# A change to a kernel

A Trainium2 kernel in Tile for eight cores. Each change is traced through the code before it is run; then its result is given, and at the end why.

## The inputs

From the reference program:

~~~python
D_MODEL = 1024
BATCH = 1
SEQ = 2048
DEPTH = 1
CTX_LEN = 256
GRID_W = 64
N_MIXERS = 4
BRANCH_W = D_MODEL // 2
MIX_W = N_MIXERS * BRANCH_W
HEAD_DIM = 64
N_HEADS_A = BRANCH_W // HEAD_DIM
A_CONV = 4
RG_C = 8.0
B_CONV = 3
C_CONV = 31
POOL_WINDOWS = (2, 4, 8, 16)
POOL_GROUP = BRANCH_W // len(POOL_WINDOWS)
N_IN_SLOTS = 11
IN_W = N_IN_SLOTS * BRANCH_W
RMS_EPS = 1e-6
LN_EPS = 1e-5
kernel_name = "hybrid_parallel_group_flow_backbone"
_drawn_inputs = setup_float32
def setup_float32(seed: int = 0) -> dict:
    key = jax.random.key(0)
    ks = jax.random.split(key, 26)
    f32 = jnp.float32
    nrm = lambda k, shape, s: jax.random.normal(k, shape, f32) * s
    u = jax.random.uniform(ks[12], (DEPTH, 2, BRANCH_W), f32, minval=0.9, maxval=0.999)
    pa = u ** (1.0 / RG_C)
    a_lam = jnp.log(pa) - jnp.log1p(-pa)
    return {
        "x": nrm(ks[0], (BATCH, SEQ, D_MODEL), 1.0),
        "c": nrm(ks[1], (BATCH, D_MODEL), 1.0),
        "ctx": nrm(ks[2], (BATCH, CTX_LEN, D_MODEL), 1.0),
        "c_ctx": nrm(ks[3], (D_MODEL,), 1.0),
        "mod_w": nrm(ks[4], (DEPTH, D_MODEL, 3 * D_MODEL), 0.5 * D_MODEL ** -0.5),
        "mod_b": nrm(ks[5], (DEPTH, 3 * D_MODEL), 0.02),
        "norm_g": 1.0 + nrm(ks[6], (DEPTH, D_MODEL), 0.05),
        "w_in": nrm(ks[7], (DEPTH, D_MODEL, IN_W), D_MODEL ** -0.5),
        "w_out": nrm(ks[8], (DEPTH, MIX_W, D_MODEL), MIX_W ** -0.5),
        "a_conv": nrm(ks[9], (DEPTH, 2, A_CONV, BRANCH_W), A_CONV ** -0.5),
        "a_wr": nrm(ks[10], (DEPTH, 2, N_HEADS_A, HEAD_DIM, HEAD_DIM), HEAD_DIM ** -0.5),
        "a_br": nrm(ks[11], (DEPTH, 2, BRANCH_W), 0.1),
        "a_wi": nrm(ks[13], (DEPTH, 2, N_HEADS_A, HEAD_DIM, HEAD_DIM), HEAD_DIM ** -0.5),
        "a_bi": nrm(ks[14], (DEPTH, 2, BRANCH_W), 0.1),
        "a_lam": a_lam,
        "b_conv": nrm(ks[15], (DEPTH, B_CONV, BRANCH_W), B_CONV ** -0.5),
        "c_conv": nrm(ks[16], (DEPTH, C_CONV, BRANCH_W), C_CONV ** -0.5),
        "c_ln_g": 1.0 + nrm(ks[17], (DEPTH, BRANCH_W), 0.05),
        "c_ln_b": nrm(ks[18], (DEPTH, BRANCH_W), 0.02),
        "c_pw": nrm(ks[19], (DEPTH, BRANCH_W, BRANCH_W), BRANCH_W ** -0.5),
        "c_pw_b": nrm(ks[20], (DEPTH, BRANCH_W), 0.02),
        "d_w": nrm(ks[21], (DEPTH, len(POOL_WINDOWS), POOL_GROUP, POOL_GROUP), POOL_GROUP ** -0.5),
        "d_b": nrm(ks[22], (DEPTH, len(POOL_WINDOWS), POOL_GROUP), 0.02),
        "d_scale": 1.0 + nrm(ks[23], (DEPTH, BRANCH_W), 0.1),
        "final_g": 1.0 + nrm(ks[24], (D_MODEL,), 0.05),
    }
def setup_float32(seed=0):
    import zlib
    import numpy as np
    out = dict(_drawn_inputs(seed))
    spreads = {}
    factors = {'ctx': 200.0,
     'a_br': 8.0,
     'a_bi': 5.6,
     'c_ln_g': 22.802,
     'c_ln_b': 55.519,
     'c_pw_b': 41.663,
     'd_b': 8.0,
     'd_scale': 6.321,
     'c_ctx': 2.73}
    for name, (base, spread) in spreads.items():
        noise = np.random.default_rng([zlib.crc32(name.encode()), seed]).standard_normal(out[name].shape)
        drawn = base * np.exp(spread * noise) if base else spread * noise
        out[name] = __import__('jax').numpy.asarray(drawn.astype(out[name].dtype))
    for name, factor in factors.items():
        out[name] = (out[name] * factor).astype(out[name].dtype)
    return out
def setup_inputs():
    return {k: jnp.asarray(v).astype(jnp.bfloat16) for k, v in setup_float32(0).items()}
~~~

## The kernel

This version passes the check below. Parts that the changes do not touch are left out, as marked.

~~~python
import numpy as np
from concourse import mybir
import concourse.bass as bass
from concourse.libnrt import PhysicalAddress, get_dma_mask_from_physical, logical_to_physical_core_id
F32 = mybir.dt.float32
BF = mybir.dt.bfloat16
AF = mybir.ActivationFunctionType
ALU = mybir.AluOpType
ET = mybir.EngineType
GRP = [list(range(8))]
ALL8 = ("core_a", "core_b", "hbm")
W = 512
VA, ZA, BB, BC, BV, ZB, CA, CG, ZC, DV, ZD = range(11)
NP = 4
def input_shard_spec():
    return {
        "x": (None, ALL8, None),
        "ctx": (None, ALL8, None),
        "mod_w": (None, None, ALL8),
        "mod_b": (None, ALL8),
        "a_conv": (None, None, None, ALL8),
        "a_wr": (None, None, ALL8, None, None),
        "a_wi": (None, None, ALL8, None, None),
        "a_br": (None, None, ALL8),
        "a_bi": (None, None, ALL8),
        "a_lam": (None, None, ALL8),
        "b_conv": (None, None, ALL8),
        "c_conv": (None, None, ALL8),
    }
def _pool_inv_counts():
    m = np.zeros((4, 32, 64), np.float32)
    for g, w in enumerate((2, 4, 8, 16)):
        def cnt(n):
            i = np.arange(n)
            return np.clip(i + w // 2, 0, n) - np.clip(i - w // 2, 0, n)
        m[g] = 1.0 / (np.outer(cnt(32), cnt(64)) * 4.0 ** (3 - g))
    return m.reshape(4, 2048)
def kernel(tc, ins, outs):
    nc = tc.nc
    inv_dram = nc.inline_tensor(_pool_inv_counts(), name="pool_inv")
    pid = nc.partition_id()
    with (
        tc.sbuf_pool(name="main", bufs=1) as P,
        tc.sbuf_pool(name="rot", bufs=2) as R2,
        tc.psum_pool(name="ps", bufs=1) as PS,
    ):
        with tc.manual_schedule(engines={ET.PE, ET.Activation, ET.DVE, ET.Pool, ET.SP}):
            _body(tc, nc, ins, outs[0][0], inv_dram, pid, P, R2, PS)
def _body(tc, nc, ins, out, inv_dram, pid, P, R2, PS):
    V, S, G_, T_, SP = nc.vector, nc.scalar, nc.gpsimd, nc.tensor, nc.sync
    def ip(name, shape=(128, 512)):
        return PS.tile(list(shape), F32, name=name, tag="ip", bufs=4)
    def cvp(name, shape=(128, 512)):
        return PS.tile(list(shape), F32, name=name, tag="cv", bufs=4)
    mod_all = P.tile([128, 8, 3, 2], F32, name="mod_all")
    hAB = P.tile([128, 8 * 8 * 288], BF, name="hAB")
    hX = [hAB[:, 4096 * p:4096 * p + 4096].rearrange("p (a r k c) -> p a r k c", a=2, r=8, k=8) for p in range(NP)]
    hXc = hAB[:, 16384:18432].rearrange("p (r k c) -> p r k c", r=8, k=8)
    fin = hAB[:, 0:16384].rearrange("p (r t d) -> p r t d", r=8, t=2)
    x1r = P.tile([128, 8, 256], BF, name="x1r")
    x2r = P.tile([128, 8, 256], BF, name="x2r")
    x3r = P.tile([128, 8, 128], BF, name="x3r")
    xo = P.tile([128, 2, 1024], BF, name="xo")
    xin = ins["x"][0].rearrange("(t p) d -> p t d", p=128)
    SP.dma_start(out=xo[:], in_=xin)
    cv = P.tile([128, 2, 8], BF, name="cv")
    S.preload_act_table_set("silu_and_others")
    S.dma_start(out=cv[:, 0], in_=ins["c"][0].rearrange("(p k) -> p k", k=8))
    rowsA = P.tile([16, 128], BF, name="rowsA")
    V.memset(rowsA[:], 0.0)
    S.dma_start(out=cv[:, 1], in_=ins["c_ctx"][:].rearrange("(p k) -> p k", k=8))
    cx = P.tile([32, 1024], BF, name="cx", tag="cx")
    SP.dma_start(out=cx[:], in_=ins["ctx"][0])
    mw = P.tile([128, 8, 384], BF, name="mw", tag="t8")
    SP.dma_start(out=mw[:], in_=ins["mod_w"][0].rearrange("(p k) n -> p k n", k=8))
    SP.dma_start(out=rowsA[8:11, :], in_=ins["mod_b"][0].rearrange("(r c) -> r c", c=128))
    SP.dma_start(out=rowsA[0:8, :], in_=ins["norm_g"][0].rearrange("(r c) -> r c", c=128))
    SP.dma_start(out=rowsA[11:12, :].rearrange("o (d c) -> o d c", d=2), in_=ins["a_lam"][:])
    idf = P.tile([128, 128], F32, name="idf")
    G_.memset(idf[:], 0.0)
    G_.affine_select(out=idf[:], in_=idf[:], compare_op=ALU.not_equal, fill=1.0,
                     base=0, pattern=[[-1, 128]], channel_multiplier=1)
    rows = P.tile([64, 128], BF, name="rows")
    V.memset(rows[:], 0.0)
    rows2 = P.tile([32, 128], BF, name="rows2")
    V.memset(rows2[:], 0.0)
    ident = P.tile([128, 128], BF, name="ident")
    cst = P.tile([128, 2], F32, name="cst")
    V.memset(cst[:, 0:1], -0.5)
    ss = P.tile([128, 4], F32, name="ss")
    V.memset(ss[:], 1024.0)
    NX, CO, XO = 2320, 4, 268
    V2 = P.tile([128, NX], BF, name="V2", tag="V2")
    V.memset(V2[:, 0:XO], 0.0)
    V.memset(V2[:, XO + 2047:NX], 0.0)
    V.tensor_copy(ident[:], idf[:])
    wr = P.tile([128, 2, 128], BF, name="wr")
    V.memset(wr[:], 0.0)
    Gd = P.tile([128, 48, 32], BF, name="Gd")
    U = P.tile([64, 2080], BF, name="U", tag="U")
    G_.memset(Gd[:], 0.0)
    G_.memset(U[:, 0:16], 0.0)
    G_.memset(U[:, 2062:2080], 0.0)
    win = ins["w_in"][0].rearrange("(k p) (s c) -> p k s c", p=128, s=11)
    def load_w(name, slots, q):
        t = P.tile([128, 8, len(slots), 64], BF, name=name, tag=name)
        for i, sl in enumerate(slots):
            q.dma_start(out=t[:, :, i], in_=win[:, :, sl, bass.ds(pid * 64, 64)])
        return t
    wDA = load_w("wDA", (DV, ZD, ZA, VA), SP)
    coll = tc.collective(replica_groups=GRP, shared_outs=[t[:] for t in (mod_all, hAB, x1r, x2r, x3r)], sems=14)
    with coll as cc:
        s_mod, s_h0, s_h0b, s_h1, s_h2, s_h3, s_hc, s_x1, s_x2, s_x3, *s_fs = cc.sems
        s_f = [s_fs[0:2], s_fs[2:4]]
        s_ha, s_h = [s_h0, s_h0b], [None, s_h1, s_h2, s_h3]
        junkt = P.tile([128, 2, 1024], BF, name="junkt", tag="x1s")
        S.activation(junkt[:, 0], xo[:, 0], AF.Square, accum_out=ss[:, 0:1])
        V.scalar_tensor_tensor(out=junkt[:, 1], in0=xo[:, 1], scalar=1.0, in1=xo[:, 1],
                               op0=ALU.mult, op1=ALU.mult, accum_out=ss[:, 1:2])
        sc = P.tile([128, 8, 2], BF, name="sc")
        S.activation(sc[:].rearrange("p k v -> p v k"), cv[:], AF.Silu)
        S.activation(junkt[0:32, 0], cx[:], AF.Square, accum_out=ss[0:32, 2:3])
        rstd = P.tile([128, 4], F32, name="rstd")
        V.tensor_scalar(out=rstd[:, 0:2], in0=ss[:, 0:2], scalar1=1.0 / 1024, scalar2=1e-6, op0=ALU.mult, op1=ALU.add)
        G_.tensor_tensor(out=rstd[:, 0:2], in0=rstd[:, 0:2], in1=cst[:, 0:1].to_broadcast([128, 2]), op=ALU.pow)
        V.tensor_scalar(out=rstd[:, 2:3], in0=ss[:, 2:3], scalar1=1.0 / 1024, scalar2=1e-6, op0=ALU.mult, op1=ALU.add)
        G_.tensor_tensor(out=rstd[:, 2:3], in0=rstd[:, 2:3], in1=cst[:, 0:1], op=ALU.pow)
        dg = P.tile([128, 3, 128], BF, name="dg")
        for t in range(2):
            V.tensor_scalar_mul(dg[:, t], ident[:], rstd[:, t:t + 1])
        hT = P.tile([128, NP * 2, 8, 32], BF, name="hT", tag="hT")
        hC = P.tile([128, 8, 32], BF, name="hC", tag="hC")
        for q in range(4):
            tp = ip("tp", (128, 2, 256))
            for kk in range(2):
                k = 2 * q + kk
                for t in range(2):
                    T_.matmul(tp[:, kk, t * 128:(t + 1) * 128], lhsT=xo[:, t, k * 128:(k + 1) * 128],
                              rhs=dg[:, t], start=True, stop=True)
            (S.copy if q % 2 else V.tensor_copy)(hT[:, :, 2 * q:2 * q + 2].rearrange("p q k j -> p k q j"),
                                                 tp[:].rearrange("p k (q j) -> p k q j", j=32))
        pcp = cvp("pcp")
        T_.matmul(pcp[:, 0:16], lhsT=rowsA[:], rhs=ident[0:16, 0:16], start=True, stop=True)
        mps = cvp("mps")
        for m in range(3):
            for k in range(8):
                T_.matmul(mps[:, 2 * m:2 * m + 2], lhsT=mw[:, k, m * 128:(m + 1) * 128],
                          rhs=sc[:, k], start=k == 0, stop=k == 7)
        pcA = P.tile([128, 16], F32, name="pcA")
        V.tensor_copy(pcA[:], pcp[:, 0:16])
        mod = P.tile([128, 3, 2], F32, name="mod")
        V.tensor_tensor(out=mod[:], in0=mps[:, 0:6].rearrange("p (m v) -> p m v", v=2),
                        in1=pcA[:, 8:11].unsqueeze(2).to_broadcast([128, 3, 2]), op=ALU.add)
        cc.remote_dma_broadcast_einops(mod_all[:].rearrange("p r m v -> p r (m v)"),
                                       mod[:].rearrange("p m v -> p (m v)"),
# ... lines 156 to 165 left out
        cc.remote_dma_broadcast_einops(hXc, hC[:], remote_sem=s_hc, repeat="R p k c -> S p R k c")
        cc.wait_inc(s_mod, 16, acquire=[mod_all[:]])
        mq = mod_all[:].rearrange("p r m v -> p (r m) v")
        shift = mq[:, 0:8]
        gate = mq[:, 16:24, 0]
        gs = P.tile([128, 8, 2], F32, name="gs")
        V.scalar_tensor_tensor(out=gs[:], in0=mq[:, 8:16], scalar=1.0,
                               in1=pcA[:, 0:8].unsqueeze(2).to_broadcast([128, 8, 2]), op0=ALU.add, op1=ALU.mult)
        shb = P.tile([128, 8, 2], BF, name="shb")
        V.tensor_copy(shb[:], shift)
        bias = P.tile([128, 5, 2], F32, name="bias")
        wva = P.tile([128, 8, 64], BF, name="wva", tag="wva")
        def fold_bias(w, i0, n):
            bp = cvp("bp")
            for i in range(n):
                for k in range(8):
                    T_.matmul(bp[:, 2 * i:2 * i + 2], lhsT=w[:, k, 2 * i:2 * i + 2].rearrange("p s c -> p (s c)"),
                              rhs=shb[:, k], start=k == 0, stop=k == 7)
            V.tensor_copy(bias[:, i0:i0 + n].rearrange("p i v -> p (i v)"), bp[:, 0:2 * n])
        def fold_scale(w):
            for k in range(8):
                V.tensor_scalar_mul(w[:, k], w[:, k], gs[:, k, 0:1])
        fold_bias(wDA, 0, 2)
        V.tensor_tensor(out=wva[:], in0=wDA[:, :, 3], in1=gs[:, :, 1:2].to_broadcast([128, 8, 64]), op=ALU.mult)
        fold_scale(wDA)
        bD, bA, bC, bB1, bB2 = [bias[:, i, 0:1] for i in range(5)]
        LAMC = pcA[:, 11:12]
        spt = P.tile([128, 4], F32, name="spt")
# ... lines 194 to 199 left out
        V.tensor_scalar(out=spt[:, 1:2], in0=LAMC, scalar1=-1.0, scalar2=0.0, op0=ALU.mult, op1=ALU.max)
        V.tensor_scalar(out=sp4, in0=spt[:, 0:1], scalar1=spt[:, 1:2], scalar2=4.0, op0=ALU.add, op1=ALU.mult)
        V.tensor_scalar_mul(nsp4, sp4, -1.0)
        def rows_in(dst, src):
            SP.dma_start(out=dst, in_=src)
        rows_in(rows[20:21, :].rearrange("o (d c) -> o d c", d=2), ins["a_br"][:])
# ... lines 206 to 220 left out
        hold = P.tile([1, 2], BF, name="hold")
        SP.dma_start(out=hold[:], in_=hT[0:1, 7, 7, 30:32])
        wzc = P.tile([128, 8, 512], BF, name="wzc", tag="wo2")
        SP.dma_start(out=wzc[:], in_=ins["w_in"][0, :, ZC * W:(ZC + 1) * W].rearrange("(k p) c -> p k c", p=128))
# ... lines 225 to 231 left out
        inv = P.tile([128, 1024], F32, name="inv")
# ... lines 233 to 235 left out
        cpw = P.tile([128, 4, 512], BF, name="cpw")
        SP.dma_start(out=cpw[:], in_=ins["c_pw"][0].rearrange("(k p) e -> p k e", p=128))
        dw = P.tile([128, 4, 128], BF, name="dw")
        SP.dma_start(out=dw[:], in_=ins["d_w"][0].rearrange("g p e -> p g e"))
        fg = P.tile([128, 1024], BF, name="fg")
        SP.dma_start(out=fg[:], in_=ins["final_g"][:].unsqueeze(0).to_broadcast([128, 1024]))
        def seq(ap, p):
            return ap.rearrange("p (r q j) -> p r q j", q=4, j=64)[:, :, p]
        def proj(wt, i, p, a=None):
            ps = ip("ipj", (128, 8, 64))
            x = hX[p].rearrange("p a r k c -> p r k a c")
            for k in range(8):
                lw = wt[:, k, 2 * i:2 * i + 2].rearrange("p s c -> p (s c)")
                if a is None:
                    T_.matmul(ps[:].rearrange("p r (a c) -> p r a c", a=2), lhsT=lw, rhs=x[:, :, k],
                              start=k == 0, stop=k == 7)
                else:
                    T_.matmul(ps[:, :, 32 * a:32 * a + 32], lhsT=lw, rhs=x[:, :, k, a], start=k == 0, stop=k == 7)
            return ps
        V12 = P.tile([128, 2, 48, 32], F32, name="V12", tag="V12")
        dvb = P.tile([128, 16, 64], BF, name="dvb")
        x2s = P.tile([128, 8, 256], BF, name="x2s")
        x2f = x2s[:].rearrange("p s j -> p (s j)")
        sza = P.tile([64, 2048], BF, name="sza", tag="sza")
        def D_piece(p, a=None):
            ps = proj(wDA, 0, p, a)
            c = slice(0, 64) if a is None else slice(32 * a, 32 * a + 32)
            for e in range(2) if a is None else (a,):
                o = Gd[64 * e:64 * e + 64, 8:40].rearrange("p (r q) c -> p r q c", q=4)[:, :, p]
                S.copy(o, ps[0:64, :, 32 * e:32 * e + 32])
            S.activation(seq(x2f[64:128], p)[:, :, c], ps[64:128, :, c], AF.Silu, bias=bD[64:128])
        def A_piece(p, a=None):
            ps = proj(wDA, 1, p, a)
            c = slice(0, 64) if a is None else slice(32 * a, 32 * a + 32)
            S.activation(seq(sza[:], p)[:, :, c], ps[0:64, :, c], AF.Silu, bias=bA[0:64])
            V.tensor_scalar_add(seq(V2[64:128, XO:XO + 2048], p)[:, :, c], ps[64:128, :, c], bA[64:128])
            V.tensor_scalar_add(seq(V2[0:64, XO - 1:XO + 2047], p)[:, :, c], ps[64:128, :, c], bA[64:128])
        ones = P.tile([128, 128], BF, name="ones")
        V.memset(ones[:], 1.0)
        avg = P.tile([128, 128], BF, name="avg")
        V.memset(avg[:], 1.0 / 512)
        i64 = P.tile([128, 64], BF, name="i64")
        V.tensor_add(i64[:], idf[:, 0:64], idf[:, 64:128])
        i32 = P.tile([128, 32], BF, name="i32")
        V.tensor_add(i32[:], i64[:, 0:32], i64[:, 32:64])
        LNG, LNB, PWB, DB, DS, BCV = 64, 68, 72, 76, 80, 84
        BR, BI, ACV, CCV = 20, 21, 26, 30
        pc = P.tile([128, 96], F32, name="pc")
        hbr = P.tile([128, 2], F32, name="hbr")
        cA = P.tile([128, 4, 64], BF, name="cA")
        cC = P.tile([128, 16, 32], BF, name="cC")
        dgg = P.tile([128, 8, 128], BF, name="dgg", tag="uT")
        gbc = P.tile([128, 1024], BF, name="gbc")
        def gate_row():
            for hh in range(2):
                gp = cvp("gp")
                for k in range(4):
                    T_.matmul(gp[:, k * 128:(k + 1) * 128], lhsT=ones[:], rhs=dgg[:, hh * 4 + k], start=True, stop=True)
                S.copy(gbc[:, hh * 512:hh * 512 + 512], gp[:])
        def consts():
            pcq = cvp("pcq")
            T_.matmul(pcq[:, 0:64], lhsT=rows[:], rhs=ident[0:64, 0:64], start=True, stop=True)
            V.tensor_copy(pc[:, 0:64], pcq[:, 0:64])
            V.tensor_scalar_mul(hbr[:], pc[:, BR:BR + 2], 0.5)
            for j in range(4):
                V.tensor_scalar(out=cA[:, j], in0=i64[:], scalar1=pc[:, ACV + j:ACV + 1 + j], scalar2=0.5,
                                op0=ALU.mult, op1=ALU.mult)
        def consts_c():
            hcw = P.tile([128, 16], F32, name="hcw")
            V.tensor_scalar_mul(hcw[:], pc[:, CCV:CCV + 16], 0.5)
            V.tensor_tensor(out=cC[:], in0=i32[:].unsqueeze(1).to_broadcast([128, 16, 32]),
                            in1=hcw[:].unsqueeze(2).to_broadcast([128, 16, 32]), op=ALU.mult)
        H12 = P.tile([128, 2, 16, 80], F32, name="H12", tag="H12")
# ... lines 309 to 314 left out
        for p in range(NP):
            if p == 0:
                for a in range(2):
                    cc.wait_inc(s_ha[a], 16, acquire=[hX[0][:, a]])
                    D_piece(0, a)
                    A_piece(0, a)
            else:
                cc.wait_inc(s_h[p], 16, acquire=[hX[p]])
                D_piece(p)
                A_piece(p)
# ... lines 325 to 333 left out
        hbc = P.tile([128, 1], F32, name="hbc")
        V.tensor_scalar_mul(hbc[:], bC, 0.5)
        cc.wait_inc(s_hc, 16, acquire=[hXc])
        psc = cvp("psc", (128, 8, 32))
        for k in range(8):
# ... lines 339 to 343 left out
        szc = P.tile([128, 4, 256], BF, name="szc")
        def zc_own(h):
            zp = cvp("zp", (128, 2, 256))
            for m in range(2):
                for k in range(8):
                    T_.matmul(zp[:, m], lhsT=wzc[:, k, (2 * h + m) * 128:(2 * h + m + 1) * 128], rhs=hT[:, :, k],
                              start=k == 0, stop=k == 7)
            yield
            S.activation(szc[:, 2 * h:2 * h + 2], zp[:], AF.Silu)
            yield
        d1 = G_.snap((pid + 6) // 8)
        d2 = G_.snap(((pid + 4) // 8) * 2)
        d4 = G_.snap(((pid + 2) // 8) * 4)
        def step(dst, src, ax, lo, hi, d):
            n = hi - lo
            if d is None:
                a, b = slice(lo - 1, hi - 1), slice(lo, hi)
            else:
                a, b = bass.ds(lo - d, n), bass.ds(lo + d, n)
            if ax == 0:
                G_.tensor_add(dst[:, lo:hi], src[:, a], src[:, b])
            else:
                G_.tensor_add(dst[:, :, lo:hi], src[:, :, a], src[:, :, b])
        va_, vb_ = V12[:, 0], V12[:, 1]
        def pool_v():
            step(va_, Gd, 0, 1, 47, None)
            step(vb_, va_, 0, 2, 46, d1)
            step(va_, vb_, 0, 4, 44, d2)
            step(vb_, va_, 0, 8, 40, d4)
        def relayout(dst, src, c0):
            for rh in range(2):
                for ch in range(2):
                    SP.dma_start(out=dst[64 * rh:64 * rh + 64, :, c0 + 32 * ch:c0 + 32 + 32 * ch],
                                 in_=src[64 * ch:64 * ch + 64, 8 + 16 * rh:24 + 16 * rh, :])
        av = P.tile([128, 2304], F32, name="av", tag="av")
        bv = P.tile([128, 2304], BF, name="bv", tag="bv")
        tx = P.tile([128, 2, 2304], BF, name="tx", tag="tx")
        ti, xcb = tx[:, 0], tx[:, 1]
        yb = P.tile([128, 2304], BF, name="yb", tag="yb")
        chunks = [(0, 256, CO, 256)] + [(256 + 512 * j, 512, XO, 2048) for j in range(4)]
        def A_conv(i):
            j0, n, base, T = chunks[i]
            t0 = j0 if i == 0 else j0 - 256
            xp = cvp("xp")
            for s in range(2):
                c0 = base + t0 - 3 + 2 * s
                T_.matmul(xp[0:64, 0:n], lhsT=cA[:, s], rhs=V2[:, c0:c0 + n], start=s == 0, stop=s == 1)
                c0 = base + T - 1 - t0 + 2 * s
                T_.matmul(xp[64:128, 0:n], lhsT=cA[:, 2 + s], rhs=V2[:, c0:c0 - n:-1], start=s == 0, stop=s == 1)
            yield
            V.tensor_copy(xcb[:, j0:j0 + n], xp[:, 0:n])
            yield
        def A_gate(i):
            j0, n, base, T = chunks[i]
            js = slice(j0, j0 + n)
            rp = cvp("rp")
            T_.matmul(rp[:, 0:n], lhsT=wr[:, 0], rhs=xcb[:, js], start=True, stop=True)
            igp = cvp("igp")
            T_.matmul(igp[:, 0:n], lhsT=wr[:, 1], rhs=xcb[:, js], start=True, stop=True)
            yield
            S.activation(av[:, js], rp[:, 0:n], AF.Tanh, bias=hbr[:, 0:1])
            S.activation(ti[:, js], igp[:, 0:n], AF.Tanh, bias=hbr[:, 1:2])
            S.activation(bv[:, js], av[:, js], AF.Tanh, scale=sp4, bias=sp4)
            V.scalar_tensor_tensor(out=ti[:, js], in0=ti[:, js], scalar=1.0, in1=xcb[:, js], op0=ALU.add, op1=ALU.mult)
            yield
        a2s = {}
        def A_exp(i):
            j0, n, base, T = chunks[i]
            js = slice(j0, j0 + n)
            S.activation(av[:, js], av[:, js], AF.Exp, scale=nsp4, bias=nsp4)
            a2 = P.tile([128, 512], F32, name="a2", tag="a2", bufs=5)
            a2s[i] = a2
            S.activation(a2[:, 0:n], av[:, js], AF.Square)
            V.scalar_tensor_tensor(out=a2[:, 0:n], in0=a2[:, 0:n], scalar=1.0, in1=bv[:, js], op0=ALU.add, op1=ALU.mult)
        def A_sqrt(i):
            n = chunks[i][1]
            S.activation(a2s[i][:, 0:n], a2s[i][:, 0:n], AF.Sqrt)
        def A_scan(i):
            j0, n, base, T = chunks[i]
            js = slice(j0, j0 + n)
            V.tensor_mul(a2s[i][:, 0:n], a2s[i][:, 0:n], ti[:, js])
            V.tensor_tensor_scan(out=yb[:, js], data0=av[:, js], data1=a2s[i][:, 0:n],
                                 initial=0.0 if i == 0 else yb[:, j0 - 1:j0], op0=ALU.mult, op1=ALU.add)
        ys = yb[:, 256:2304]
        x1s = P.tile([128, 8, 256], BF, name="x1s", tag="x1s")
        x1f = x1s[:].rearrange("p s j -> p (s j)")
        def A_out(j):
            yp = cvp("yp")
            T_.matmul(yp[0:64], lhsT=ident[:, 0:64], rhs=ys[:, 512 * j:512 * j + 512], start=True, stop=False)
            c0 = 2047 - 512 * j
            rv = ys[:, c0:c0 - 512:-1] if c0 >= 512 else ys[:, c0::-1]
            T_.matmul(yp[0:64], lhsT=ident[:, 64:128], rhs=rv, start=False, stop=True)
            yield
            V.tensor_mul(x1f[0:64, 512 * j:512 * j + 512], yp[0:64], sza[:, 512 * j:512 * j + 512])
            yield
        def C_piece(p):
            ps = proj(wC, 0, p)
            yield
            tg = R2.tile([64, 8, 64], BF, name="tg")
            S.activation(tg[:], ps[64:128], AF.Tanh, scale=0.5, bias=hbc[64:128])
            V.tensor_scalar_add(tg[:], tg[:], 1.0)
            V.scalar_tensor_tensor(out=seq(U[:, 15:15 + 2048], p), in0=ps[0:64], scalar=bC[0:64], in1=tg[:],
                                   op0=ALU.add, op1=ALU.mult)
            yield
        U4 = P.tile([128, 2, 2076], BF, name="U4", tag="t8")
        x3s = P.tile([128, 8, 128], BF, name="x3s")
        def C_spread():
            for s in range(4):
                for g in range(2):
                    SP.dma_start(out=U4[s * 32:(s + 1) * 32, g], in_=U[g * 32:(g + 1) * 32, s:s + 2076])
        def C_conv(q):
            up = cvp("up", (128, 4, 128))
            for m in range(8):
                for h in range(2):
                    for g in range(2):
                        l0 = h * 64 + g * 32
                        c0 = q * 1024 + h * 128 + 4 * m
                        rhs = U4[:, g, c0:c0 + 896].rearrange("p (r j) -> p r j", j=128)[:, 0::2]
                        T_.matmul(up[l0:l0 + 32], lhsT=cC[:, g * 8 + m], rhs=rhs, start=m == 0, stop=m == 7,
                                  tile_position=(0, l0))
            S.copy(x3s[:, 4 * q:4 * q + 4], up[:])
        tbz = P.tile([128, 2, 8, 64], BF, name="tbz")
        def B1_piece(p):
            ps = proj(wB, 0, p)
            yield
            tb = R2.tile([64, 8, 64], BF, name="tb")
            V.tensor_scalar_add(tb[:], ps[64:128], bB1[64:128])
            V.scalar_tensor_tensor(out=seq(Pb[:, 1:2049], p), in0=ps[0:64], scalar=bB1[0:64], in1=tb[:],
                                   op0=ALU.add, op1=ALU.mult)
            yield
        def B_conv(j):
            bp = cvp("bp")
            for s in range(3):
                T_.matmul(bp[64:128], lhsT=cB[:, s], rhs=Pb[:, 512 * j + s:512 * j + s + 512],
                          start=s == 0, stop=s == 2, tile_position=(0, 64))
            S.copy(x1f[64:128, 512 * j:512 * j + 512], bp[64:128])
        def B2_piece(p):
            ps = proj(wB, 1, p)
            yield
            o = tbz[64:128, p % 2]
            S.activation(o, ps[0:64], AF.Silu, bias=bB2[0:64])
            V.scalar_tensor_tensor(out=o, in0=ps[64:128], scalar=bB2[64:128], in1=o, op0=ALU.add, op1=ALU.mult)
            V.tensor_mul(seq(x1f[64:128], p), seq(x1f[64:128], p), o)
            yield
        wod = ins["w_out"][0]
        wo = [None] * 4
        def load_wo(i, tag):
            wo[i] = P.tile([128, 4, 1024], BF, name="wo%d" % i, tag=tag)
            if i >= 2:
                SP.dma_start(out=wo[i][:], in_=wod[512 * i:512 * i + 512].rearrange("(k p) e -> p k e", p=128))
            else:
                for s in range(2):
                    SP.dma_start(out=wo[i][64 * s:64 * s + 64],
                                 in_=wod[512 * s + 256 * i:512 * s + 256 * i + 256].rearrange("(r c) e -> c r e", c=64))
        def gate_wo(i, e=V, bs=range(4)):
            for b in bs:
                e.tensor_mul(wo[i][:, b], wo[i][:, b], gbc[:])
        S.preload_act_table_set("exp_and_others")
        relayout(dvb, Gd, 0)
        pool_v()
        relayout(hb_, vb_, 8)
        step(ha_, hb_, 1, 1, 79, None)
        step(hb_, ha_, 1, 2, 78, d1)
        step(ha_, hb_, 1, 4, 76, d2)
        step(hb_, ha_, 1, 8, 72, d4)
        G_.tensor_mul(ha_[:, :, 8:72], hb_[:, :, 8:72], inv[:].rearrange("p (r c) -> p r c", c=64))
        for rh in range(2):
            l = slice(64 * rh, 64 * rh + 64)
            G_.tensor_tensor(out=x2f[0:64, 1024 * rh:1024 * rh + 1024].rearrange("p (r c) -> p r c", c=64),
                             in0=ha_[l, :, 8:72], in1=dvb[l], op=ALU.subtract)
        cp = [C_piece(p) for p in range(4)]
        av_ = [A_conv(i) for i in range(5)]
        ag = [A_gate(i) for i in range(5)]
        b1 = [B1_piece(p) for p in range(4)]
        b2 = [B2_piece(p) for p in range(4)]
        zo = [zc_own(h) for h in range(2)]
        ao = [A_out(j) for j in range(4)]
        Pb = P.tile([64, 2050], BF, name="Pb", tag="Pb")
        V.memset(Pb[:, 0:1], 0.0)
        V.memset(Pb[:, 2049:2050], 0.0)
        def run(*gens):
            for g in gens:
                next(g)
# ... lines 527 to 551 left out
        run(ag[4], b1[1])
        pcr = cvp("pcr")
        T_.matmul(pcr[:, 0:32], lhsT=rows2[:], rhs=ident[0:32, 0:32], start=True, stop=True)
        A_exp(3)
        A_exp(4)
        run(b1[2], b1[2])
        V.tensor_copy(pc[:, 64:96], pcr[:, 0:32])
        cB = P.tile([64, 3, 64], BF, name="cB")
        for j in range(3):
            V.tensor_scalar_mul(cB[:, j], i64[0:64], pc[0:64, BCV + j:BCV + 1 + j])
        for i in range(5):
            A_sqrt(i)
# ... lines 564 to 569 left out
        C_conv(1)
        cc.remote_dma_broadcast_einops(x2r[:], x2s[:], remote_sem=s_x2, rearrange="R p (S a) c -> S p (R a) c")
        cc.wait_inc(s_x2, 16, acquire=[x2r[:]])
        cc.remote_dma_broadcast_einops(x3r[:], x3s[:], remote_sem=s_x3, rearrange="R p (S a) c -> S p (R a) c")
        cc.wait_inc(s_x3, 16, acquire=[x3r[:]])
        run(zo[0], zo[1])
        A_scan(2)
        for j in range(4):
            B_conv(j)
        A_scan(3)
        run(zo[0], zo[1])
        A_scan(4)
        load_wo(3, "V12")
        uT = P.tile([128, 4, 256], BF, name="uT", tag="uT")
        x3v = x3r[:].rearrange("p (g e) t -> p g e t", e=2)
        for e in range(2):
            for h in range(2):
                SP.dma_start(out=uT[64 * e:64 * e + 64, :, h * 128:h * 128 + 128], in_=x3v[64 * h:64 * h + 64, :, e])
        pT = P.tile([128, 4, 256], BF, name="pT", tag="wC")
        szd = P.tile([128, 4, 256], BF, name="szd", tag="hT")
        x2v = x2r[:].rearrange("p (g e) t -> p g e t", e=2)
        for e in range(2):
            SP.dma_start(out=pT[64 * e:64 * e + 64], in_=x2v[0:64, :, e])
            SP.dma_start(out=szd[64 * e:64 * e + 64], in_=x2v[64:128, :, e])
        load_wo(2, "wo2")
        load_wo(0, "av")
        load_wo(1, "tx")
        gate_wo(3, G_)
        run(b2[0], b2[0])
        mp = cvp("mp")
        for k in range(4):
            T_.matmul(mp[:, 0:256], lhsT=avg[:], rhs=uT[:, k], start=k == 0, stop=k == 3)
        uc = P.tile([128, 4, 256], F32, name="uc", tag="U")
        V.tensor_tensor(out=uc[:], in0=uT[:], in1=mp[:, 0:256].unsqueeze(1).to_broadcast([128, 4, 256]), op=ALU.subtract)
        usq = P.tile([128, 4, 256], BF, name="usq", tag="cx")
        S.activation(usq[:], uc[:], AF.Square)
        run(b2[1], b2[1])
        run(ao[0], ao[1])
        vp = cvp("vp")
        for t in range(2):
            for k in range(4):
                T_.matmul(vp[:, t:t + 1], lhsT=usq[:, k, t * 128:t * 128 + 128], rhs=avg[:, 0:1], start=k == 0, stop=k == 3)
        lr = P.tile([128, 2], F32, name="lr")
        V.tensor_scalar_add(lr[:], vp[:, 0:2], 1e-5)
        G_.tensor_tensor(out=lr[:], in0=lr[:], in1=cst[:, 0:1].to_broadcast([128, 2]), op=ALU.pow)
        gate_wo(2, G_)
        run(ao[0], ao[1])
        onesf = P.tile([128, 128], F32, name="onesf", tag="hC")
        V.memset(onesf[:], 1.0)
        dbs = P.tile([128, 4], F32, name="dbs")
        V.tensor_mul(dbs[:], pc[:, DB:DB + 4], pc[:, DS:DS + 4])
        run(ao[2], ao[3])
        dgl = P.tile([128, 2, 128], F32, name="dgl", tag="wva")
        for t in range(2):
            V.tensor_scalar_mul(dgl[:, t], idf[:], lr[:, t:t + 1])
        run(ao[2], ao[3])
        run(b2[2])
        lb = cvp("lb")
        for t in range(2):
            T_.matmul(lb[:, t * 128:t * 128 + 128], lhsT=onesf[:], rhs=dgl[:, t], start=True, stop=True)
        run(b2[2])
        V.tensor_tensor(out=uc[:], in0=uc[:], in1=lb[:, 0:256].unsqueeze(1).to_broadcast([128, 4, 256]), op=ALU.mult)
        catD = P.tile([128, 4, 256], BF, name="catD", tag="sza")
        tqs = []
        for h in range(2):
            dp = cvp("dp", (128, 2, 256))
            for gg in range(2):
                g = 2 * h + gg
                T_.matmul(dp[:, gg], lhsT=dw[:, g], rhs=pT[:, g], start=True, stop=True)
            for gg in range(2):
                g = 2 * h + gg
                tq = P.tile([128, 256], BF, name="tq", tag="tq", bufs=4)
# ... lines 642 to 644 left out
        for g in range(4):
            V.tensor_mul(catD[:, g], tqs[g][:], szd[:, g])
        su = P.tile([128, 4, 256], BF, name="su", tag="uT")
        run(b2[3])
        for k in range(4):
            S.activation(su[:, k], uc[:, k], AF.Silu, scale=pc[:, LNG + k:LNG + 1 + k], bias=pc[:, LNB + k:LNB + 1 + k])
        cc.remote_dma_broadcast_einops(x1r[:], x1s[:], remote_sem=s_x1, rearrange="R p (S a) c -> S p (R a) c")
        cc.wait_inc(s_x1, 16, acquire=[x1r[:]])
        ops = {}
        for t in range(2):
            for dh in range(2):
                ops[t, dh] = ip("op")
                T_.matmul(ops[t, dh][:], lhsT=ident[:], rhs=xo[:, t, dh * 512:dh * 512 + 512], start=True, stop=False)
        def outp(t, dh, lhs, w, last=False):
            T_.matmul(ops[t, dh][:], lhsT=lhs[:, t * 128:t * 128 + 128], rhs=w[:, dh * 512:dh * 512 + 512],
                      start=False, stop=last)
        def out_d(t):
            for dh in range(2):
                for g in range(4):
                    outp(t, dh, catD[:, g], wo[3][:, g])
        def out_c(t):
            for dh in range(2):
                for g in range(4):
                    outp(t, dh, catC[:, g], wo[2][:, g])
        gate_wo(0)
        out_d(0)
        catC = P.tile([128, 4, 256], BF, name="catC", tag="cx")
        for m in range(4):
            yq = cvp("yq")
            for k in range(4):
                T_.matmul(yq[:, 0:256], lhsT=cpw[:, k, m * 128:(m + 1) * 128], rhs=su[:, k], start=k == 0, stop=k == 3)
            V.scalar_tensor_tensor(out=catC[:, m], in0=yq[:, 0:256], scalar=pc[:, PWB + m:PWB + 1 + m],
                                   in1=szc[:, m], op0=ALU.add, op1=ALU.mult)
        gate_wo(1)
        out_c(0)
        fo = P.tile([128, 2, 1024], BF, name="fo", tag="V2")
        j3 = P.tile([128, 2, 512], BF, name="j3", tag="dvb")
        fs = P.tile([128, 2, 4], F32, name="fs")
        for t in range(2):
            for dh in range(2):
                for r in range(8):
                    outp(t, dh, x1r[:, r], wo[r // 4][:, r % 4], last=r == 7)
                if t == 0 and dh == 1:
                    out_d(1)
                    out_c(1)
                S.activation(j3[:, dh], ops[t, dh][:], AF.Square, accum_out=fs[:, t, dh:dh + 1])
            V.tensor_add(fs[:, t, 2:3], fs[:, t, 0:1], fs[:, t, 1:2])
            V.tensor_scalar(out=fs[:, t, 2:3], in0=fs[:, t, 2:3], scalar1=1.0 / 1024, scalar2=1e-6,
                            op0=ALU.mult, op1=ALU.add)
            G_.tensor_tensor(out=fs[:, t, 3:4], in0=fs[:, t, 2:3], in1=cst[:, 0:1], op=ALU.pow)
            for dh in range(2):
                ds_ = slice(dh * 512, dh * 512 + 512)
                V.scalar_tensor_tensor(out=fo[:, t, ds_], in0=ops[t, dh][:], scalar=fs[:, t, 3:4], in1=fg[:, ds_],
                                       op0=ALU.mult, op1=ALU.mult)
            ov = out.rearrange("(r t p) d -> p r t d", t=2, p=128)
            for arm in tc.SwitchCoreId([ET.Pool, ET.SP], n=256):
                rank = arm.logical % 8
                if rank:
                    dst = logical_to_physical_core_id(arm.logical - rank, arm.node_id_4, trn_type="TRN2")
                    pa = PhysicalAddress.from_phys(dst)
                    for dh in range(2):
                        ds_ = slice(dh * 512, dh * 512 + 512)
                        cc.remote_dma(fin[:, rank, t, ds_], fo[:, t, ds_], remote_sem=s_f[t][dh], pid=pa.pnc,
                                      routing_id=pa.rid, dma_engine_mask=get_dma_mask_from_physical(arm.pa.phys, dst))
                else:
                    total = 0
                    for r in range(1, 8):
                        src = logical_to_physical_core_id(arm.logical + r, arm.node_id_4, trn_type="TRN2")
                        total += bin(get_dma_mask_from_physical(src, arm.pa.phys)).count("1")
                    SP.dma_start(out=ov[:, 0, t], in_=fo[:, t])
                    for dh in range(2):
                        ds_ = slice(dh * 512, dh * 512 + 512)
                        cc.wait_inc(s_f[t][dh], total, acquire=[fin[:, 1:8, t, ds_]])
                        SP.dma_start(out=ov[:, 1:8, t, ds_], in_=fin[:, 1:8, t, ds_])
~~~

## The check

Each version is built for the chip and then run in the instruction-level simulator with its race detector on. The run must end, and the outputs must be finite and agree with the reference within bounds. A version can fail by a data race, a semaphore race, a deadlock, NaN or inf, wrong values, a read of memory that it has not written, or a refusal by the build. The simulator fills memory that was never written with NaN and refuses most reads of bytes that still belong to an earlier tile. Tile gives a tile its slot at its first write; tiles of one tag take their slots in the order in which the code first writes them, while other ready work may be reordered; a deadlock over slots is found when the kernel is built.

## Change 1, to the kernel above

~~~diff
--- before.py
+++ after.py
@@ -56,7 +56,7 @@
     hAB = P.tile([128, 8 * 8 * 288], BF, name="hAB")
     hX = [hAB[:, 4096 * p:4096 * p + 4096].rearrange("p (a r k c) -> p a r k c", a=2, r=8, k=8) for p in range(NP)]
     hXc = hAB[:, 16384:18432].rearrange("p (r k c) -> p r k c", r=8, k=8)
-    fin = hAB[:, 0:16384].rearrange("p (r t d) -> p r t d", r=8, t=2)
+    fin = hAB[:, 0:16384].rearrange("p (r u d) -> p r u d", r=8, u=4)
     x1r = P.tile([128, 8, 256], BF, name="x1r")
     x2r = P.tile([128, 8, 256], BF, name="x2r")
     x3r = P.tile([128, 8, 128], BF, name="x3r")
@@ -87,6 +87,7 @@
     ident = P.tile([128, 128], BF, name="ident")
     cst = P.tile([128, 2], F32, name="cst")
     V.memset(cst[:, 0:1], -0.5)
+    V.memset(cst[:, 1:2], 512e-6)
     ss = P.tile([128, 4], F32, name="ss")
     V.memset(ss[:], 1024.0)
     NX, CO, XO = 2320, 4, 268
@@ -108,10 +109,10 @@
             q.dma_start(out=t[:, :, i], in_=win[:, :, sl, bass.ds(pid * 64, 64)])
         return t
     wDA = load_w("wDA", (DV, ZD, ZA, VA), SP)
-    coll = tc.collective(replica_groups=GRP, shared_outs=[t[:] for t in (mod_all, hAB, x1r, x2r, x3r)], sems=14)
+    coll = tc.collective(replica_groups=GRP, shared_outs=[t[:] for t in (mod_all, hAB, x1r, x2r, x3r)], sems=18)
     with coll as cc:
         s_mod, s_h0, s_h0b, s_h1, s_h2, s_h3, s_hc, s_x1, s_x2, s_x3, *s_fs = cc.sems
-        s_f = [s_fs[0:2], s_fs[2:4]]
+        s_f = [s_fs[0:2], s_fs[2:4], s_fs[4:6], s_fs[6:8]]
         s_ha, s_h = [s_h0, s_h0b], [None, s_h1, s_h2, s_h3]
         junkt = P.tile([128, 2, 1024], BF, name="junkt", tag="x1s")
         S.activation(junkt[:, 0], xo[:, 0], AF.Square, accum_out=ss[:, 0:1])
@@ -427,14 +428,21 @@
         ys = yb[:, 256:2304]
         x1s = P.tile([128, 8, 256], BF, name="x1s", tag="x1s")
         x1f = x1s[:].rearrange("p s j -> p (s j)")
-        def A_out(j):
+        def A_out(jp):
             yp = cvp("yp")
-            T_.matmul(yp[0:64], lhsT=ident[:, 0:64], rhs=ys[:, 512 * j:512 * j + 512], start=True, stop=False)
-            c0 = 2047 - 512 * j
-            rv = ys[:, c0:c0 - 512:-1] if c0 >= 512 else ys[:, c0::-1]
-            T_.matmul(yp[0:64], lhsT=ident[:, 64:128], rhs=rv, start=False, stop=True)
-            yield
-            V.tensor_mul(x1f[0:64, 512 * j:512 * j + 512], yp[0:64], sza[:, 512 * j:512 * j + 512])
+            for e in range(2):
+                c = 1024 * jp + 512 * e
+                T_.matmul(yp[64 * e:64 * e + 64], lhsT=ident[:, 0:64], rhs=ys[:, c:c + 512], start=True, stop=False,
+                          tile_position=(0, 64 * e))
+            for e in range(2):
+                c0 = 2047 - 1024 * jp - 512 * e
+                rv = ys[:, c0:c0 - 512:-1] if c0 >= 512 else ys[:, c0::-1]
+                T_.matmul(yp[64 * e:64 * e + 64], lhsT=ident[:, 64:128], rhs=rv, start=False, stop=True,
+                          tile_position=(0, 64 * e))
+            yield
+            for e in range(2):
+                c = 1024 * jp + 512 * e
+                V.tensor_mul(x1f[0:64, c:c + 512], yp[64 * e:64 * e + 64], sza[:, c:c + 512])
             yield
         def C_piece(p):
             ps = proj(wC, 0, p)
@@ -471,12 +479,16 @@
             V.scalar_tensor_tensor(out=seq(Pb[:, 1:2049], p), in0=ps[0:64], scalar=bB1[0:64], in1=tb[:],
                                    op0=ALU.add, op1=ALU.mult)
             yield
-        def B_conv(j):
+        def B_conv(jp):
             bp = cvp("bp")
             for s in range(3):
-                T_.matmul(bp[64:128], lhsT=cB[:, s], rhs=Pb[:, 512 * j + s:512 * j + s + 512],
-                          start=s == 0, stop=s == 2, tile_position=(0, 64))
-            S.copy(x1f[64:128, 512 * j:512 * j + 512], bp[64:128])
+                for e in range(2):
+                    c = 1024 * jp + 512 * e + s
+                    T_.matmul(bp[64 - 64 * e:128 - 64 * e], lhsT=cB[:, s], rhs=Pb[:, c:c + 512],
+                              start=s == 0, stop=s == 2, tile_position=(0, 64 - 64 * e))
+            for e in range(2):
+                c = 1024 * jp + 512 * e
+                S.copy(x1f[64:128, c:c + 512], bp[64 - 64 * e:128 - 64 * e])
         def B2_piece(p):
             ps = proj(wB, 1, p)
             yield
@@ -517,7 +529,7 @@
         b1 = [B1_piece(p) for p in range(4)]
         b2 = [B2_piece(p) for p in range(4)]
         zo = [zc_own(h) for h in range(2)]
-        ao = [A_out(j) for j in range(4)]
+        ao = [A_out(j) for j in range(2)]
         Pb = P.tile([64, 2050], BF, name="Pb", tag="Pb")
         V.memset(Pb[:, 0:1], 0.0)
         V.memset(Pb[:, 2049:2050], 0.0)
@@ -574,8 +586,8 @@
         cc.wait_inc(s_x3, 16, acquire=[x3r[:]])
         run(zo[0], zo[1])
         A_scan(2)
-        for j in range(4):
-            B_conv(j)
+        B_conv(0)
+        B_conv(1)
         A_scan(3)
         run(zo[0], zo[1])
         A_scan(4)
@@ -618,11 +630,9 @@
         V.memset(onesf[:], 1.0)
         dbs = P.tile([128, 4], F32, name="dbs")
         V.tensor_mul(dbs[:], pc[:, DB:DB + 4], pc[:, DS:DS + 4])
-        run(ao[2], ao[3])
         dgl = P.tile([128, 2, 128], F32, name="dgl", tag="wva")
         for t in range(2):
             V.tensor_scalar_mul(dgl[:, t], idf[:], lr[:, t:t + 1])
-        run(ao[2], ao[3])
         run(b2[2])
         lb = cvp("lb")
         for t in range(2):
@@ -650,22 +660,30 @@
             S.activation(su[:, k], uc[:, k], AF.Silu, scale=pc[:, LNG + k:LNG + 1 + k], bias=pc[:, LNB + k:LNB + 1 + k])
         cc.remote_dma_broadcast_einops(x1r[:], x1s[:], remote_sem=s_x1, rearrange="R p (S a) c -> S p (R a) c")
         cc.wait_inc(s_x1, 16, acquire=[x1r[:]])
-        ops = {}
-        for t in range(2):
-            for dh in range(2):
-                ops[t, dh] = ip("op")
-                T_.matmul(ops[t, dh][:], lhsT=ident[:], rhs=xo[:, t, dh * 512:dh * 512 + 512], start=True, stop=False)
-        def outp(t, dh, lhs, w, last=False):
-            T_.matmul(ops[t, dh][:], lhsT=lhs[:, t * 128:t * 128 + 128], rhs=w[:, dh * 512:dh * 512 + 512],
-                      start=False, stop=last)
+        ops = []
+        for u in range(4):
+            op = ip("op")
+            ops.append(op)
+            for h in range(2):
+                T_.matmul(op[64 * h:64 * h + 64], lhsT=ident[:, 64 * (u % 2):64 * (u % 2) + 64],
+                          rhs=xo[:, u // 2, h * 512:h * 512 + 512], start=True, stop=False, tile_position=(0, 64 * h))
+        def outp(u, lhs, w, last=False):
+            for h in range(2):
+                T_.matmul(ops[u][64 * h:64 * h + 64], lhsT=lhs[:, u * 64:u * 64 + 64], rhs=w[:, h * 512:h * 512 + 512],
+                          start=False, stop=last, tile_position=(0, 64 * h))
         def out_d(t):
-            for dh in range(2):
+            for u in (2 * t, 2 * t + 1):
                 for g in range(4):
-                    outp(t, dh, catD[:, g], wo[3][:, g])
+                    outp(u, catD[:, g], wo[3][:, g])
         def out_c(t):
-            for dh in range(2):
+            for u in (2 * t, 2 * t + 1):
                 for g in range(4):
-                    outp(t, dh, catC[:, g], wo[2][:, g])
+                    outp(u, catC[:, g], wo[2][:, g])
+        fgq = P.tile([128, 512], BF, name="fgq", tag="dvb")
+        pair = P.tile([128, 128], F32, name="pair", tag="V2")
+        for h in range(2):
+            V.tensor_scalar_mul(fgq[64 * h:64 * h + 64], fg[64 * h:64 * h + 64, 512 * h:512 * h + 512], 32.0)
+            V.tensor_add(pair[:, 64 * h:64 * h + 64], idf[:, 0:64], idf[:, 64:128])
         gate_wo(0)
         out_d(0)
         catC = P.tile([128, 4, 256], BF, name="catC", tag="cx")
@@ -677,42 +695,48 @@
                                    in1=szc[:, m], op0=ALU.add, op1=ALU.mult)
         gate_wo(1)
         out_c(0)
-        fo = P.tile([128, 2, 1024], BF, name="fo", tag="V2")
-        j3 = P.tile([128, 2, 512], BF, name="j3", tag="dvb")
-        fs = P.tile([128, 2, 4], F32, name="fs")
-        for t in range(2):
-            for dh in range(2):
-                for r in range(8):
-                    outp(t, dh, x1r[:, r], wo[r // 4][:, r % 4], last=r == 7)
-                if t == 0 and dh == 1:
-                    out_d(1)
-                    out_c(1)
-                S.activation(j3[:, dh], ops[t, dh][:], AF.Square, accum_out=fs[:, t, dh:dh + 1])
-            V.tensor_add(fs[:, t, 2:3], fs[:, t, 0:1], fs[:, t, 1:2])
-            V.tensor_scalar(out=fs[:, t, 2:3], in0=fs[:, t, 2:3], scalar1=1.0 / 1024, scalar2=1e-6,
-                            op0=ALU.mult, op1=ALU.add)
-            G_.tensor_tensor(out=fs[:, t, 3:4], in0=fs[:, t, 2:3], in1=cst[:, 0:1], op=ALU.pow)
-            for dh in range(2):
-                ds_ = slice(dh * 512, dh * 512 + 512)
-                V.scalar_tensor_tensor(out=fo[:, t, ds_], in0=ops[t, dh][:], scalar=fs[:, t, 3:4], in1=fg[:, ds_],
-                                       op0=ALU.mult, op1=ALU.mult)
-            ov = out.rearrange("(r t p) d -> p r t d", t=2, p=128)
+        j3 = P.tile([128, 512], BF, name="j3", tag="bv")
+        fs = P.tile([128, 4, 2], F32, name="fs")
+        ov = out.rearrange("(r u t) (h d) -> u h t r d", u=4, t=64, h=2)
+        def finish(u):
+            sp_ = cvp("sp")
+            T_.matmul(sp_[:, 0:1], lhsT=pair[:], rhs=cst[:, 1:2], start=True, stop=False)
+            S.activation(j3[:], ops[u][:], AF.Square, accum_out=fs[:, u, 0:1])
+            yield
+            T_.matmul(sp_[:, 0:1], lhsT=pair[:], rhs=fs[:, u, 0:1], start=False, stop=True)
+            V.tensor_copy(fs[:, u, 1:2], sp_[:, 0:1])
+            G_.tensor_tensor(out=fs[:, u, 1:2], in0=fs[:, u, 1:2], in1=cst[:, 0:1], op=ALU.pow)
+            V.scalar_tensor_tensor(out=fin[:, 0, u], in0=ops[u][:], scalar=fs[:, u, 1:2], in1=fgq[:],
+                                   op0=ALU.mult, op1=ALU.mult)
             for arm in tc.SwitchCoreId([ET.Pool, ET.SP], n=256):
                 rank = arm.logical % 8
                 if rank:
                     dst = logical_to_physical_core_id(arm.logical - rank, arm.node_id_4, trn_type="TRN2")
                     pa = PhysicalAddress.from_phys(dst)
-                    for dh in range(2):
-                        ds_ = slice(dh * 512, dh * 512 + 512)
-                        cc.remote_dma(fin[:, rank, t, ds_], fo[:, t, ds_], remote_sem=s_f[t][dh], pid=pa.pnc,
-                                      routing_id=pa.rid, dma_engine_mask=get_dma_mask_from_physical(arm.pa.phys, dst))
+                    cc.remote_dma(fin[:, rank, u], fin[:, 0, u], remote_sem=s_f[u][rank // 4], pid=pa.pnc,
+                                  routing_id=pa.rid, dma_engine_mask=get_dma_mask_from_physical(arm.pa.phys, dst))
                 else:
-                    total = 0
-                    for r in range(1, 8):
-                        src = logical_to_physical_core_id(arm.logical + r, arm.node_id_4, trn_type="TRN2")
-                        total += bin(get_dma_mask_from_physical(src, arm.pa.phys)).count("1")
-                    SP.dma_start(out=ov[:, 0, t], in_=fo[:, t])
-                    for dh in range(2):
-                        ds_ = slice(dh * 512, dh * 512 + 512)
-                        cc.wait_inc(s_f[t][dh], total, acquire=[fin[:, 1:8, t, ds_]])
-                        SP.dma_start(out=ov[:, 1:8, t, ds_], in_=fin[:, 1:8, t, ds_])
+                    for f in range(2):
+                        total = 0
+                        for r in range(max(1, 4 * f), 4 * f + 4):
+                            src = logical_to_physical_core_id(arm.logical + r, arm.node_id_4, trn_type="TRN2")
+                            total += bin(get_dma_mask_from_physical(src, arm.pa.phys)).count("1")
+                        cc.wait_inc(s_f[u][f], total, acquire=[fin[:, max(1, 4 * f):4 * f + 4, u]])
+                        for h in range(2):
+                            SP.dma_start(out=ov[u, h, :, 4 * f:4 * f + 4], in_=fin[64 * h:64 * h + 64, 4 * f:4 * f + 4, u])
+            yield
+        fin_ = [finish(u) for u in range(4)]
+        def out_x(u, prev=None):
+            for r in range(8):
+                if r == 4 and prev is not None:
+                    run(prev)
+                outp(u, x1r[:, r], wo[r // 4][:, r % 4], last=r == 7)
+            run(fin_[u])
+        out_x(0)
+        out_x(1, fin_[0])
+        out_d(1)
+        run(fin_[1])
+        out_c(1)
+        out_x(2)
+        out_x(3, fin_[2])
+        run(fin_[3])
~~~

### Trace

1. The hunks, in diff order.
 - `fin` becomes `p (r u d)`, r=8, u=4, d=512, over the same `hAB[:, 0:16384]`.
 - `cst[:, 1:2]` gets 512e-6.
 - `sems` goes from 14 to 18; `s_f` becomes four pairs.
 - `A_out(jp)` fills both halves of one `cv` bank. `ao` has two entries, and the `ao[2], ao[3]` runs go.
 - `B_conv(jp)` likewise fills both halves, with two calls.
 - `ops` becomes four `ip` banks by 64-token group u, with the column half h on partitions 64h.
 - `fgq` (tag `dvb`) and `pair` (tag `V2`) are new; `fo` goes; `j3` moves to tag `bv`; `fs` is reshaped.
 - `finish(u)` uses `sp_` (tag `cv`), writes `fin[:, 0, u]`, sends it, waits per half of the ranks and stores through a new `ov`.
 - `out_x` interleaves the matmuls with the generators.

2. Semaphores. Ten names precede `*s_fs`, so 18 leaves eight, which fill `s_fs[0:2]` to `s_fs[6:8]`. A sender uses `s_f[u][rank // 4]`: ranks 1, 2, 3 raise index 0 and ranks 4 to 7 raise index 1. The wait sums `range(max(1, 4 * f), 4 * f + 4)`, which is 1..3 for f=0 and 4..7 for f=1, with the same mask function as the sender. Can another increment meet a wait? Each (u, f) pair is waited once, and every sender raises it once per u. The sets match exactly.

3. `A_out`. For jp=0, e=0 writes `yp[0:64]` from ys columns 0..511 and e=1 writes `yp[64:128]` from 512..1023. The reversed operands start at 2047 and 1535. For jp=1, e=1, c0=511 takes `ys[:, c0::-1]`, which is 512 columns. Does the second `start=True` erase the first half's bits? The Trainium skill's PSUM page limits the clearing to the bank's quadrants that the matmul writes; e=0 owns quadrants 0 and 1, and e=1 owns 2 and 3. Both have K=128 and differ only in column tile, which may share a bank. The accumulation survives.

4. `V.tensor_mul(x1f[0:64, c:c + 512], yp[64 * e:64 * e + 64], sza[:, c:c + 512])` has inputs that start at partitions 64 and 0. The hang and the compiler refusal concern two SBUF inputs (the Trainium skill, VectorE page); here one is in PSUM. Two entries, each advanced by the two remaining `run(ao[0], ao[1])` lines, cover columns 0..2047 before x1s is sent. Both runs follow `A_scan(4)`, so the reversed reads have their data.

5. `B_conv`. e=0 writes `bp[64:128]` at position (0, 64); e=1 writes `bp[0:64]` at (0, 0). Both read `cB` and `Pb` from partition 0 with K=64, hence the same row tile and different column tiles. The last columns are 1024+512+2 = 1538 up to 2050, the end of `Pb`. The copy from `bp[0:64]` to `x1f[64:128]` is a ScalarE move between partition ranges, the kind `D_piece` makes from `ps[0:64]` to `Gd[64 * e:...]`. Calls 0 and 1 fill 2048 columns, and both precede `b2`, which multiplies into them.

6. The `cv` ring in the altered stretch: mp, two yp, vp is four tiles. DVE order after vp is `lr`, which reads vp, then the yp multiplications; lb takes the slot of mp, whose reader precedes it. No tile waits for a reader queued behind its own writer.

7. `ops`. Four `op` tiles take the four `ip` slots after the last projection, whose readers ran in `b2[3]`. The seed for u=3 is `ident[:, 64:128]` times `xo[:, 1, h*512:...]`, giving tokens 192..255, as `(t p)` in `xin` orders them. `lhs[:, u * 64:u * 64 + 64]` names the same tokens. Each h starts in its own quadrants. Accumulation for u=0, 1 is d, c, x; for u=2, 3 `out_d(1)` and `out_c(1)` precede `out_x(2)`. Every u gets all sixteen terms, and `last` is on its final one.

8. Normalisation. `pair[k, m]` is 1 where k and m agree modulo 64, so its product sums the two column halves of a token. The constant contributes 2 × 512e-6 = 1024 × 1e-6. The pow gives 1/(32·sqrt(mean + 1e-6)), and `fgq` carries the factor 32, exact in bf16. `fgq[64h:]` takes fg columns 512h, matching the ops layout. Both operands of the `pair` matmuls are F32. `sp_` starts alone in its bank, and its second matmul adds.

9. Generators. `finish` has two yields. `fin_[0]` is advanced in `out_x(0)` and at r=4 of `out_x(1)`; `fin_[1]` at the end of `out_x(1)` and after `out_d(1)`; `fin_[2]` in `out_x(2)` and inside `out_x(3)`; `fin_[3]` at the end of `out_x(3)` and in the last line. Each second stage comes after its Square is issued. Could PE and ScalarE wait on each other? Square(u) needs only matmuls already issued for u, so no cycle forms.

10. Tags. `pair` needs 512 bytes in the V2 slot of 4640, `fgq` 1024 in dvb's 2048, `j3` 1024 in bv's 4608. The printed readers of V2 (`A_conv`), dvb (the subtraction) and bv (`A_exp`) come earlier. Omitted lines might name these tags; the printed ones raise no conflict. SBUF does not grow.

11. `fin[:, 0, u]` is now written locally on shared memory. Row r=0 covers hAB elements 0..2047, which is `hX[0][:, 0]` (8×8×32). Arrivals there were acquired by `cc.wait_inc(s_ha[a], 16, acquire=[hX[0][:, a]])`, and its projection readers precede on a tracked tile. Does a peer write there later? Remote targets are `fin[:, rank, u]` with rank at least 1, and only on rank 0. So slot 0 is private.

12. Can a sender overwrite rank 0's hX while rank 0 still reads it? The sent data depend on x1r, acquired after rank 0's own broadcast, which needs x1s, completed by `b2[3]`. The earlier projections precede it, and the PSUM page states that MATMULs complete in program order. This closes it.

13. Output. `ov[u, h, :, 4f:4f+4]` is (64, 4, 512), as is `fin[64h:64h+64, 4f:4f+4, u]`; row r·256 + u·64 + t is right. For f=0 the store includes local r=0, written by DVE on a tracked tile, while r=1..3 are acquired. Rank 0's SP waits need only sends that other ranks make without rank 0's later help.

14. Weighing: nothing found fails. The riskiest new access is the local write of `fin[:, 0, u]` into memory that peers had filled, closed by the `s_ha` acquire and by every remote target having rank at least 1. The forecast is a pass, with a small doubt for tag uses in omitted lines.

Verdict before the run: it passes the check (chance of passing: 87 in 100).

### Result

The version passed the check.

## Why change 1 passed

A near version was refused by the build:

~~~text
ValueError: I-1221 (InstTensorTensor): ins[0], tensor 'sp_1209', is in PSUM, which the Pool engine (nc.gpsimd) cannot read or write, and the compiler refuses it. Issue this instruction on nc.vector or nc.scalar, or give it a tensor in SBUF
~~~

From that version to this one:

~~~diff
--- before.py
+++ after.py
@@ -705,5 +705,6 @@
             yield
             T_.matmul(sp_[:, 0:1], lhsT=pair[:], rhs=fs[:, u, 0:1], start=False, stop=True)
-            G_.tensor_tensor(out=fs[:, u, 1:2], in0=sp_[:, 0:1], in1=cst[:, 0:1], op=ALU.pow)
+            V.tensor_copy(fs[:, u, 1:2], sp_[:, 0:1])
+            G_.tensor_tensor(out=fs[:, u, 1:2], in0=fs[:, u, 1:2], in1=cst[:, 0:1], op=ALU.pow)
             V.scalar_tensor_tensor(out=fin[:, 0, u], in0=ops[u][:], scalar=fs[:, u, 1:2], in1=fgq[:],
                                    op0=ALU.mult, op1=ALU.mult)
~~~

The place where it could most easily have broken is the change of engine inside `finish(u)`. The sum of the two column halves now comes from TensorE, so `sp_` is a `cvp` tile in PSUM, while the `ALU.pow` that needs it is issued on `G_`, the Pool engine.

The line that keeps it right is `V.tensor_copy(fs[:, u, 1:2], sp_[:, 0:1])`: DVE moves the column to SBUF, and the pow then reads and writes only `fs` and `cst`. In the near version the pow had `in0=sp_[:, 0:1]`, and the build refused it with I-1221: ins[0], tensor `sp_1209`, "is in PSUM, which the Pool engine (nc.gpsimd) cannot read or write". Apart from the added copy, that `in0` is the only operand that differs, so the pair is certain. The deciding rule stands in the message and in the Trainium skill's PSUM page alike. The old code had no such hop, since its sums stayed in `fs`.

The arithmetic around it also holds. `pair` has two ones per column, so the 512e-6 in `cst[:, 1:2]` adds 1024 × 1e-6. The pow gives 1/(32·sqrt(mean + 1e-6)), and the 32.0 in `fgq` cancels the 32. `fin[:, 0, u]` is never a remote target, because only nonzero ranks send, to `fin[:, rank, u]`.

On a chip. No chip run of this version is shown, and a pass in the simulator leaves that open.

The trace in hindsight. The forecast was right. 

Steps 8 and 11 to 13 carry most of it: the sum, the private row 0 of `fin` and the store. The place where the near version failed was not examined: step 8 says "The pow gives" without asking where the Pool operand lies, and no step names the copy out of `sp_`. Step 14 put the risk on `fin[:, 0, u]` instead.

Steps 7 and 12 take `b2[3]` as complete, yet only one `run(b2[3])` is printed and the generator has two yields; the other advance must lie in left-out lines. The result settles this and step 10's doubt about tag uses in left-out lines, for the simulator only.

To carry over. When a statistic moves from an SBUF accumulator to a matmul output, check the engine of each consumer: a Pool instruction such as `G_.tensor_tensor` needs the value copied from PSUM to SBUF first, by DVE or ScalarE.
